# A change to a kernel

A Trainium2 kernel in raw Bass. Each change is traced through the code before it is run; then its result is given, and at the end why.

## The inputs

From the reference program:

~~~python
D_MODEL = 1024
BATCH = 1
SEQ = 256
DEPTH = 1
N_HEADS = 8
HEAD_DIM = 64
ATTN_WIDTH = N_HEADS * HEAD_DIM
IDX_HEADS = 8
IDX_DIM = 64
TOPK_MAX = 256
Q_BLOCK = 128
CONV_CH = 512
CONV_WIDTH = 31
D_FF = -(-8 * D_MODEL // (3 * 256)) * 256
N_MOD = 6
EPS = 1e-6
CHUNK = 64
N_MEM = 256
ROPE_THETA = 10000.0
NEG = -1e30
A_HEADS = 4
A_DK = 64
A_DV = 2 * A_DK
A_QK_W = A_HEADS * 2 * A_DK
A_WIDTH = A_HEADS * A_DV
B_HEADS = 8
B_DH = 64
B_WIDTH = B_HEADS * B_DH
B_LEFT_CHUNKS = 8
B_MAX_REL = 256
X_HEADS = 4
X_DH = D_MODEL // X_HEADS
D_FF_2 = -(-(8 * D_MODEL) // (3 * 256)) * 256
OFF_QA = 0
OFF_KA = OFF_QA + A_QK_W
OFF_VA = OFF_KA + A_QK_W
OFF_QB = OFF_VA + A_WIDTH
OFF_KB = OFF_QB + B_WIDTH
OFF_VB = OFF_KB + B_WIDTH
OFF_GA = OFF_VB + B_WIDTH
OFF_GB = OFF_GA + D_MODEL
IN_COLS = OFF_GB + D_MODEL
_drawn_inputs = setup_inputs
def setup_inputs(seed=0):
    out = dict(first_inputs(seed))
    for name, value in second_inputs(seed + 1).items():
        if name != "x":
            out[name + "_2"] = value
    return out
def setup_inputs(seed=0):
    import zlib
    import numpy as np
    out = dict(_drawn_inputs(seed))
    spreads = {}
    factors = {'norm_mix_g': 4.509,
     'b_dw': 6.16,
     'conv_ln_g': 8.0,
     'conv_ln_b': 8.0,
     'norm_ffn_g': 7.095,
     'lam_q1_2': 8.0,
     'lam_k1_2': 3.133,
     'rel_bias_2': 7.682,
     'norm_cross_g_2': 8.0,
     'norm_mem_g_2': 7.19,
     'lam_q2_2': 3.784,
     'lam_k2_2': 2.764,
     'norm_ffn_g_2': 8.0}
    for name, (base, spread) in spreads.items():
        noise = np.random.default_rng([zlib.crc32(name.encode()), seed]).standard_normal(out[name].shape)
        drawn = base * np.exp(spread * noise) if base else spread * noise
        out[name] = __import__('jax').numpy.asarray(drawn.astype(out[name].dtype))
    for name, factor in factors.items():
        out[name] = (out[name] * factor).astype(out[name].dtype)
    return out
~~~

## The kernel

This version passes the check below. Parts that the changes do not touch are left out, as marked.

~~~python
from contextlib import ExitStack
import concourse.bass as bass
from concourse import mybir
from concourse.alu_op_type import AluOpType as ALU
F32 = mybir.dt.float32
F32R = mybir.dt.float32r
ACT = mybir.ActivationFunctionType
AX_X = mybir.AxisListType.X
P = 128
SEQ = 256
TT = SEQ // P
D = 1024
KD = D // P
W = 512
DFF = 2816
KF = DFF // P
GW = 256
NSLAB_FF = DFF // GW
EPS = 1e-6
HEADS, DH = 8, 64
# ... lines 21 to 23 left out
CG = 4
# ... lines 25 to 33 left out
E_QA, E_KA, E_VA, E_QB, E_KB, E_VB, E_GA, E_GB = 0, 512, 1024, 1536, 2048, 2560, 3072, 4096
# ... lines 35 to 65 left out
P_IN2, U_IN2 = 139, 23
P_UA, U_UA = 179, 33
P_UB, U_UB = 183, 35
P_OUT2, U_OUT2 = 187, 37
P_CQ, U_CQ = 195, 39
P_CO, U_CO = 203, 41
P_FI2, U_FI2 = 211, 43
# ... lines 73 to 86 left out
N_MEM, N_H1, N_H2, N_FINAL1, N_M2, N_CR, N_F2, N_FINAL2 = range(8)
F_OF = {N_MEM: 0, N_H1: 1, N_H2: 2, N_M2: 3, N_CR: 4, N_F2: 5}
V_C, V_MIX, V_FFN, V_MIX2, V_CROSS, V_MEM, V_FFN2, V_CLG, V_CLB, V_BDW, V_SUB, V_ADA = \
    0, 8, 16, 24, 32, 40, 48, 56, 60, 64, 68, 69
V_ROWS = V_ADA + 48
def build(nc, a, out):
# ... lines 93 to 108 left out
    a_hi = sb("a_hi", [P, KD, SEQ], F32R)
    a_lo = sb("a_lo", [P, KD, SEQ], F32R)
# ... lines 111 to 125 left out
    def C(name, lo=0, hi=None):
        c0, c1 = cols[name]
        return const[:, c0 + lo:(c1 if hi is None else c0 + hi)]
    ident, ones, mean512 = C("ident"), C("ones"), C("mean512")
    vt = sb("vectors_T", [P, V_ROWS])
# ... lines 131 to 134 left out
    stat = sb("row_stats", [P, 64])
    d_stat = sb("component_stats", [P, 32])
# ... lines 137 to 140 left out
    xs_u = sb("scaled_rows", [P, TT, D], at=u_at)
    f_u = sb("feature_rows", [P, KD, SEQ], at=u_at + 8192)
# ... lines 143 to 153 left out
    qaT = sb("qaT", [P, CG, SEQ], at=u_at)
    kaT = sb("kaT", [P, CG, SEQ], at=u_at + 4096)
    qbT = sb("qbT", [P, CG, SEQ], at=u_at + 8192)
    kbT = sb("kbT", [P, CG, SEQ], at=u_at + 12288)
    rel_rows = sb("rel_bias_rows", [P, HEADS, SEQ], at=u_at + 16384)
    qxT = sb("qxT", [P, KD, SEQ], at=u_at)
    qx_rows = sb("qx_rows", [P, TT, D], at=u_at + 8192)
# ... lines 161 to 163 left out
    s_work = sb("masked_scores", [P, 2, 2, SEQ], at=w_at + 2048)
    p_work = sb("probabilities", [P, 2, 2, SEQ], at=w_at + 6144)
    pT = sb("probabilities_T", [P, 2, TT, P], at=w_at + 10240)
    bias_t = sb("bias_tile", [P, SEQ], at=w_at + 12288)
    relu_t = sb("relu_tile", [P, 2, SEQ], at=w_at + 6144)
    ff_act = sb("silu_rows", [P, TT, GW], at=w_at)
    ff_hid = sb("hidden_rows", [P, TT, GW], at=w_at + 2048)
# ... lines 171 to 175 left out
    bank = [nc.alloc_psum_tensor(f"bank{i}", [P, W], F32) for i in range(8)]
# ... lines 177 to 181 left out
    acc_free = [S("acc0_free"), S("acc1_free")]
# ... lines 183 to 187 left out
    nt = {k: S("norm_" + k) for k in ("sumsq", "mean", "rstd", "rows0", "rows1", "turned", "feat_act",
                                      "feat_dve", "hi", "lo")}
    out_done = S("out_done")
    class Named:
        def __init__(self):
            self.made = {}
        def __getitem__(self, name):
            if name not in self.made:
                self.made[name] = S(name)
# ... lines 197 to 210 stand in the diff
        kind, _, counts = family(tag)
        return sem[kind + "_" + name] if name in counts else sem[tag + name]
    def after(tag, name, value):
# ... lines 214 to 219 stand in the diff
    def pair_src(wt, k0, j):
        v = wt.rearrange("(k p) (h n) -> p k h n", p=P, h=2)
        return [v[:, k0:k0 + 4, h, bass.ds(j * GW, GW)] for h in range(2)]
    w2 = {n: a[n].rearrange("o k n -> (o k) n") for n in (
# ... lines 224 to 230 left out
    def _(sp):
# ... lines 232 to 240 left out
        def load(b, src, wide=None, i=0, step=0):
            if b >= RAW:
                sp.wait_ge(lo_ready, last_piece_of(b - RAW) + 1 + i * step)
            dst = raw[:, b % RAW, :]
            if wide == "small":
                dst = dst[:, 0:KD * SMALL].rearrange("p (k n) -> p k n", k=KD)
            elif wide == "pair":
                dst = dst.rearrange("p (k h n) -> p k h n", k=4, h=2)
                sp.dma_start(dst[:, :, 1, :], src[1]).then_inc(second_landed[b % RAW], 16)
                dst, src = dst[:, :, 0, :], src[0]
            elif wide == "long":
                dst = dst.rearrange("p (k n) -> p k n", k=2)
                if pair_blocks(b):
                    sp.dma_start(dst[:, 1, :], src[:, 1, :]).then_inc(second_landed[b % RAW], 16)
                    dst, src = dst[:, 0, :], src[:, 0, :]
            else:
                dst = dst.rearrange("p (k n) -> p k n", k=4)
            sp.dma_start(dst, src).then_inc(raw_landed[b % RAW], 16)
# ... lines 259 to 283 left out
        def load_ff(b, win, wout):
# ... lines 285 to 291 left out
            for j in range(3):
                load(b + j, v[:, 2 * j:2 * j + 2, :], "long")
            with sp.Fori(0, 2) as i:
# ... lines 295 to 307 stand in the diff
        for n, name in ((94, "w_out_2"), (98, "w_cq_2"), (102, "w_co_2")):
            for j in range(4):
                load(n + j, slab_src(w2[name], 4 * (j % 2), (j // 2) * W))
            if n == 94:
                sp.wait_ge(sem["final1_done"], TT)
                sp.dma_start(final_g[:], a["norm_final_g_2"].partition_broadcast(P)).then_inc(final_landed, 16)
# ... lines 314 to 319 left out
    def _(pool):
# ... lines 321 to 328 left out
        def rstd(n):
            pool.wait_ge(nt["mean"], n + 1)
            pool.tensor_tensor(stat[:, 4:6], stat[:, 2:4], C("half", 0, 2), ALU.pow).then_inc(nt["rstd"], 1)
# ... lines 332 to 343 left out
        pool.tensor_tensor(stat[:, 62:64], stat[:, 60:62], C("half", 0, TT), ALU.pow).then_inc(sem["ln_rstd"], 1)
# ... lines 345 to 351 left out
        pool.tensor_tensor(stat[:, 24:32], stat[:, 16:24], C("half", 0, 8), ALU.pow).then_inc(sem["sub_rstd"], 1)
# ... lines 353 to 356 left out
    def _(pe):
# ... lines 358 to 362 left out
        def piece(p, u, j, n, i=0, kbase=0, norm=None, ready=None, hidden=None, pair=None):
            pe.wait_ge(lo_ready, p + 1 + i * 8)
            if norm is not None:
                pe.wait_ge(nt["lo"], 4 * F_OF[norm] + j + 1)
            if ready is not None:
                pe.wait_ge(*ready)
            if j == 0 and u >= 2 and hidden is None:
                for t in range(TT):
                    pe.wait_ge(acc_free[t], u - (pair is None) + i * 2)
            elif j == 0 and hidden is not None:
                pe.wait_ge(hidden[0], hidden[1] + i * 4)
            wh = w_hi[:, p % RING, :].rearrange("p (k n) -> p k n", k=2)
            wl = w_lo[:, p % RING, :].rearrange("p (k n) -> p k n", k=2)
            for kk in range(2):
                kt = 2 * j + kk
                for t in range(TT):
                    last = mm3(bank[2 * (u % 2 if pair is None else pair) + t][:], kbase + kt, t, a_hi, a_lo,
                               wh[:, kk, :], wl[:, kk, :],
                               kt == 0, kt == 2 * n - 1)
            last.then_inc(piece_used, 1)
# ... lines 383 to 385 left out
        def turn(n, src):
            for g in range(4):
                if g == 0:
                    pe.wait_ge(nt["rows0"], F_OF[n] + 1)
                    pe.wait_ge(nt["rows1"], F_OF[n] + 1)
                for kk in range(2):
                    kt = 2 * g + kk
                    for t in range(TT):
# ... lines 394 to 399 stand in the diff
                    c = src_cols + (2 * g + kk) * P
                    for t in range(TT):
                        last = pe.transpose(bank[b0 + g][:, kk * SEQ + t * P:kk * SEQ + (t + 1) * P],
                                            src[:, t, c:c + P], ident)
# ... lines 404 to 483 left out
        def attention(tag, q, k, v_cols, pv_banks, between=None):
# ... lines 485 to 566 left out
        def feed_forward(p, u, norm, tag, gate_slot=None):
# ... lines 568 to 585 left out
            for kt in range(KF):
# ... lines 587 to 593 left out
                for t in range(TT):
                    ts = slice(t * P, (t + 1) * P)
                    for n, (lhs, w) in enumerate(((f_hi, wh), (f_hi, wl), (f_lo, wh))):
                        for c in range(2):
                            last = pe.matmul(bank[2 * t + c][:], lhs[:, kt, ts], w[:, c * W:(c + 1) * W],
# ... lines 599 to 611 stand in the diff
        turn4(0, E_QA, z, sem["t2"])
# ... lines 613 to 630 stand in the diff
            h, t = DS[n]
            pe.wait_ge(*after("d_", "mix", n + 1))
            if n >= 1:
                pe.wait_ge(*after("d_", "pT", n))
            for kt in range(t + 1):
                last = pe.transpose(bank[6][:, kt * P:(kt + 1) * P], p_work[:, n % 2, 0, kt * P:(kt + 1) * P], ident)
            last.then_inc(event("d_", "turned"), 1)
        def d_values(n):
# ... lines 639 to 645 stand in the diff
        pe.wait_ge(*after("b_", "pT", 16))
        d_scores(0)
        for n in range(len(DS)):
# ... lines 649 to 654 stand in the diff
        pe.wait_ge(sem["ya"], TT)
        turn4(4, 0, z, sem["y2_turned"])
# ... lines 657 to 669 stand in the diff
        pe.wait_ge(acc_free[1], U_CQ + 2)
        for g in range(4):
            for kk in range(2):
                kt = 2 * g + kk
# ... lines 674 to 707 left out
                x_values(n - 1)
        x_values(len(DS) - 1)
# ... lines 710 to 716 stand in the diff
        def conv(p, n=1, i=0):
            for q in range(p, p + n):
                b, half = block_of(q)
                act.wait_ge(raw_landed[b % RAW], 16 * (b // RAW + 1) + i * 16)
                if pair_blocks(b):
                    act.wait_ge(second_landed[b % RAW], 16 * pair_blocks(b) + i * 16)
                if q >= RING:
                    act.wait_ge(piece_used, q - RING + 1 + i * 8)
                m = KD * SMALL if q == P_SMALL else PIECE
                act.activation(w_hi[:, q % RING, 0:m], raw[:, b % RAW, half * PIECE:half * PIECE + m], ACT.Copy)\
# ... lines 727 to 734 stand in the diff
                    act.wait_ge(*done(t))
                act.activation(junk[:, t, :], src[:, t, :], ACT.Square, accum_out=stat[:, t:t + 1])\
                    .then_inc(nt["sumsq"], 1)
        def rows1(n, src, dst):
            act.wait_ge(nt["rstd"], n + 1)
            act.wait_ge(nt["sumsq"], TT * (n + 1))
            act.activation(dst[:, 1, :], src[:, 1, :], ACT.Copy, scale=stat[:, 5:6]).then_inc(nt["rows1"], 1)
        def features(n, f, gain, shift, between=None):
            fi = F_OF[n]
            for g in (0, 2):
                act.wait_ge(nt["turned"], 4 * fi + g + 1)
                for kk in range(2):
                    kt = 2 * g + kk
                    last = act.activation(f[:, kt, :], bank[4 + g][:, kk * SEQ:(kk + 1) * SEQ], ACT.Identity,
                                          scale=gain[:, kt:kt + 1],
                                          bias=0.0 if shift is None else shift[:, kt:kt + 1])
                last.then_inc(nt["feat_act"], 1)
            for g in range(4):
                act.wait_ge(nt["feat_dve" if g % 2 else "feat_act"], 2 * fi + g // 2 + 1)
# ... lines 754 to 759 stand in the diff
        act.wait_ge(sem["mem_landed"], 16)
        sumsq(N_MEM, mem_rows, xs_z)
        rows1(N_MEM, mem_rows, xs_z)
        act.wait_ge(sem["vec_copied"], 1)
        act.activation(stat[:, 8:16], vt[:, V_C:V_C + 8], ACT.Silu).then_inc(sem["c_act"], 1)
        features(N_MEM, f_z, vt[:, V_MEM:V_MEM + 8], None, P_CKV)
        for s in range(4):
# ... lines 767 to 777 left out
            if s == 0:
                act.wait_ge(sem["x_landed"], 16)
                sumsq(N_H1, x, xs_z)
                rows1(N_H1, x, xs_z)
        act.wait_ge(sem["gains"], 1)
        features(N_H1, f_z, gain1, modT[:, 0:8])
        conv(P_IN1, 4)
        act.wait_ge(piece_used, P_SMALL + 1)
# ... lines 786 to 803 stand in the diff
        with act.Fori(0, 2) as i:
            for s in range(2):
                conv(P_IN1 + 8 + 4 * s + 4, 4, i)
                slab_out(P_IN1 + 8 + 4 * s + 3, U_IN1 + 2 + s, s * W, ACT.Copy, i)
# ... lines 808 to 812 left out
        for n in range(TT * HEADS):
            keys = P * (n // HEADS + 1)
# ... lines 815 to 826 left out
        def softmax_steps(tag, between=None):
            for n, (h, t) in enumerate(STEPS):
                keys = P * (t + 1)
                act.wait_ge(*after(tag, "negmax", n + 1))
                if n >= 2:
                    act.wait_ge(*after(tag, "turned", n - 1))
                act.activation(p_work[:, n % 2, 0, 0:keys], s_work[:, n % 2, 0, 0:keys], ACT.Exp,
                               bias=stat[:, 34 + n % 2:35 + n % 2], accum_out=stat[:, 36 + t * 8 + h:37 + t * 8 + h])\
                    .then_inc(event(tag, "exp"), 1)
                act.wait_ge(*after(tag, "turned", n + 1))
                if n >= 2:
                    act.wait_ge(*after(tag, "pv", n - 1))
                act.activation(pT[:, n % 2, 0:t + 1, :], bank[6][:, 0:keys].rearrange("p (k n) -> p k n", k=t + 1),
                               ACT.Copy).then_inc(event(tag, "pT"), 1)
                if between is not None:
                    between(n)
# ... lines 843 to 855 left out
        for g in range(CG):
            last = act.activation(conv_in[:, g, 0:SEQ], conv_out[:, g, :], ACT.Silu,
                                  scale=vt[:, V_CLG + g:V_CLG + g + 1], bias=vt[:, V_CLB + g:V_CLB + g + 1])
# ... lines 859 to 863 left out
        def merged_hi(tag):
            for g in range(4):
                act.wait_ge(*after(tag, "merged_turned", g + 1))
                act.activation(a_hi[:, 2 * g:2 * g + 2, :], two(4 + g), ACT.Copy).then_inc(event(tag, "hi"), 1)
        merged_hi("m1_")
        conv(P_OUT1 + 4, 4)
        conv(P_FI1, 4)
# ... lines 871 to 881 stand in the diff
                act.activation(dst, two(4 + s % 2), ACT.Copy).then_inc(event(tag, "hidden_hi"), 1)
            conv(p + 4, 4)
            with act.Fori(0, 5) as i:
# ... lines 885 to 894 left out
            with act.Fori(0, 2) as i:
                conv(p + 6, 8, i)
# ... lines 897 to 913 stand in the diff
            if n >= 2:
                act.wait_ge(*after("d_", "turned", n - 1))
            for c in range(2):
                k = 2 * (n % 2) + c
                act.activation(p_work[:, n % 2, c, 0:keys], s_work[:, n % 2, c, 0:keys], ACT.Exp,
                               bias=d_stat[:, 4 + k:5 + k], accum_out=d_stat[:, 8 + k:9 + k]).then_inc(event("d_", "exp"), 1)
            act.wait_ge(*after("d_", "turned", n + 1))
            if n >= 2:
# ... lines 922 to 930 stand in the diff
        for g in range(2):
            act.wait_ge(sem["y2_turned"], 3 + g)
            act.activation(a_hi[:, 4 + 2 * g:6 + 2 * g, :], two(6 + g), ACT.Copy).then_inc(sem["y2_hi"], 1)
        conv(P_UB, 4)
        conv(P_OUT2, 4)
# ... lines 936 to 948 stand in the diff
        for n in range(8):
            h, t = n // 2, n % 2
            act.wait_ge(*after("x_", "negmax", n + 1))
            if n >= 2:
                act.wait_ge(*after("x_", "turned", n - 1))
            act.activation(p_work[:, n % 2, 0, :], bank[4 + n % 2][:, 0:SEQ], ACT.Exp, scale=1.0 / 16,
                           bias=stat[:, 34 + n % 2:35 + n % 2], accum_out=stat[:, 36 + t * 4 + h:37 + t * 4 + h])\
                .then_inc(event("x_", "exp"), 1)
            act.wait_ge(*after("x_", "turned", n + 1))
            if n >= 2:
                act.wait_ge(*after("x_", "pv", n - 1))
            act.activation(pT[:, n % 2, :, :], bank[6][:, 0:SEQ].rearrange("p (k n) -> p k n", k=2), ACT.Copy)\
                .then_inc(event("x_", "pT"), 1)
# ... lines 962 to 971 stand in the diff
        def conv(p, n=1, i=0):
            for q in range(p, p + n):
                b, half = block_of(q)
                dve.wait_ge(hi_ready, q + 1 + i * 8)
                m = KD * SMALL if q == P_SMALL else PIECE
                dve.tensor_tensor(w_lo[:, q % RING, 0:m], raw[:, b % RAW, half * PIECE:half * PIECE + m],
                                  w_hi[:, q % RING, 0:m], ALU.subtract).then_inc(lo_ready, 1)
        def two(b):
            return bank[b][:].rearrange("p (k n) -> p k n", k=2)
        def mean(n):
            dve.wait_ge(nt["sumsq"], TT * (n + 1))
            dve.tensor_scalar(stat[:, 2:4], stat[:, 0:2], 1.0 / D, EPS, ALU.mult, ALU.add).then_inc(nt["mean"], 1)
        def rows0(n, src, dst):
            dve.wait_ge(nt["rstd"], n + 1)
            dve.tensor_scalar(dst[:, 0, :], src[:, 0, :], stat[:, 4:5], None, ALU.mult).then_inc(nt["rows0"], 1)
        def features(n, f, gain, shift, between=None):
            fi = F_OF[n]
            for g in (1, 3):
                dve.wait_ge(nt["turned"], 4 * fi + g + 1)
                for kk in range(2):
                    kt = 2 * g + kk
                    ps = bank[4 + g][:, kk * SEQ:(kk + 1) * SEQ]
                    if shift is None:
                        last = dve.tensor_scalar(f[:, kt, :], ps, gain[:, kt:kt + 1], None, ALU.mult)
                    else:
                        last = dve.tensor_scalar(f[:, kt, :], ps, gain[:, kt:kt + 1], shift[:, kt:kt + 1],
                                                 ALU.mult, ALU.add)
                last.then_inc(nt["feat_dve"], 1)
            for g in range(4):
                dve.wait_ge(nt["hi"], 4 * fi + g + 1)
                ks = slice(2 * g, 2 * g + 2)
# ... lines 1003 to 1008 stand in the diff
        def ada_ops(k0, slab, slot, i=0, step=0):
            for k in (k0, k0 + 1):
# ... lines 1011 to 1057 left out
        with dve.Fori(0, 2) as i:
            for s in range(2):
                for k in range(4):
                    ada_ops(2 * k, 6 + s, ada_acc[:, bass.ds(i * 2 + (2 + s), 1), :].rearrange("p o n -> p (o n)"), i, 2)
                    conv(P_IN1 + 8 + 4 * s + 4 + k, 1, i)
        def project_slabs(p, u, c0, n):
            with dve.Fori(0, n // 2) as i:
                for s in range(2):
# ... lines 1066 to 1073 stand in the diff
            for c in range(2):
                last = dve.tensor_copy(ki2[:, t, c, :], z[:, t, C_KI:C_WI])
        last.then_inc(sem["ki_copied"], 1)
        dve.tensor_scalar(wi_s[:], z[:, :, C_WI:C_U], HEADS ** -0.5, None, ALU.mult).then_inc(sem["wi_scaled"], 1)
# ... lines 1078 to 1098 left out
        for n in range(TT * HEADS):
            t, h = n // HEADS, n % HEADS
            keys = P * (t + 1)
# ... lines 1102 to 1104 left out
            add = C("causal", SEQ - keys) if h == 0 else score[:, t, 0:keys]
# ... lines 1106 to 1125 left out
        for t in range(TT):
            keys = P * (t + 1)
# ... lines 1128 to 1145 left out
        def softmax_steps(tag, bias_of, between=None):
            for n, (h, t) in enumerate(STEPS):
                keys = P * (t + 1)
                bias = bias_of(n, h, t, keys)
                dve.wait_ge(*after(tag, "scores", n + 1))
                if n >= 2:
                    dve.wait_ge(*after(tag, "exp", n - 1))
                dve.tensor_tensor_reduce(s_work[:, n % 2, 0, 0:keys], bank[4 + n % 2][:, 0:keys], bias, DH ** -0.5,
                                         -3e38, ALU.add, ALU.max, stat[:, 32 + n % 2:33 + n % 2])\
                    .then_inc(event(tag, "max"), 1)
                dve.wait_ge(*after(tag, "max", n + 1))
                dve.tensor_scalar(stat[:, 34 + n % 2:35 + n % 2], stat[:, 32 + n % 2:33 + n % 2], -1.0, None, ALU.mult)\
                    .then_inc(event(tag, "negmax"), 1)
                if between is not None:
                    between(n)
# ... lines 1161 to 1251 left out
        dve.tensor_tensor(a_lo[:, 4:8, :], conv_in[:, :, 0:SEQ], a_hi[:, 4:8, :], ALU.subtract).then_inc(sem["conv_lo"], 1)
        gated_second(P_PC, U_PA, C_GB, "m1_")
        merged_lo("m1_")
        project_out(P_OUT1, U_OUT1, g_mix, "m1_")
# ... lines 1256 to 1267 stand in the diff
                    .then_inc(event(tag, "hidden_lo"), 1)
            conv(p + 4, 4)
            with dve.Fori(0, 5) as i:
# ... lines 1271 to 1293 left out
        def final_norm(n, landed, done):
            mean(n)
            dve.wait_ge(final_landed, landed)
            dve.wait_ge(nt["rstd"], n + 1)
            for t in range(TT):
                dve.scalar_tensor_tensor(out=x[:, t, :], in0=x[:, t, :], scalar=stat[:, 4 + t:5 + t], in1=final_g[:],
# ... lines 1300 to 1311 stand in the diff
            turned = xs_u[:, t, :].rearrange("p (h d) -> p h d", d=DH)
            cs = C("cos", t * DH, (t + 1) * DH).unsqueeze(1).to_broadcast([P, 16, DH])
            sn_lo = C("sin", t * DH, t * DH + 32).unsqueeze(1).to_broadcast([P, 16, 32])
            sn_hi = C("sin", t * DH + 32, (t + 1) * DH).unsqueeze(1).to_broadcast([P, 16, 32])
            dve.tensor_tensor(turned[:, :, 0:32], heads[:, :, 32:64], sn_lo, ALU.mult)
            dve.tensor_tensor(turned[:, :, 32:64], heads[:, :, 0:32], sn_hi, ALU.mult).then_inc(sem["rope"], 1)
# ... lines 1318 to 1332 left out
        def band_bias(n, h, t, keys):
            if t == 0:
                if n:
                    dve.wait_ge(*after("b_", "max", n))
                dve.scalar_tensor_tensor(out=bias_t[:], in0=rel_rows[:, h, ::-1], scalar=8.0, in1=C("chunk"),
                                         op0=ALU.mult, op1=ALU.add).then_inc(event("b_", "bias"), 1)
# ... lines 1339 to 1345 stand in the diff
            h, t = n // 2, n % 2
            keys = P * (t + 1)
            par = n % 2
            def d_mix(m):
# ... lines 1350 to 1357 left out
                dve.tensor_scalar(p_work[:, q, 1, 0:ks], p_work[:, q, 1, 0:ks], d_stat[:, 16 + q:17 + q], None, ALU.mult)\
                    .then_inc(event("d_", "second"), 1)
                dve.wait_ge(*after("d_", "second", m + 1))
                dve.scalar_tensor_tensor(out=p_work[:, q, 0, 0:ks], in0=p_work[:, q, 0, 0:ks],
                                         scalar=d_stat[:, 12 + 2 * q:13 + 2 * q], in1=p_work[:, q, 1, 0:ks],
                                         op0=ALU.mult, op1=ALU.subtract).then_inc(event("d_", "mix"), 1)
            dve.wait_ge(*after("d_", "scores", n + 1))
# ... lines 1365 to 1384 stand in the diff
        for t in range(TT):
            for h in range(4):
                r = z[:, t, h * P:(h + 1) * P]
                last = dve.tensor_tensor_reduce(tmp_rows[:, t, h * P:(h + 1) * P], r, r, 1.0, 0.0, ALU.mult, ALU.add,
# ... lines 1389 to 1397 left out
        for g in range(2):
            dve.wait_ge(sem["y2_turned"], g + 1)
            dve.tensor_scalar(f_u[:, 2 * g:2 * g + 2, :], two(4 + g), vt[:, V_SUB:V_SUB + 1], 1.0 - (0.8 - 0.6),
                              ALU.mult, ALU.mult).then_inc(sem["ya_feat"], 1)
        for g in range(2):
            dve.wait_ge(sem["y2_hi"], g + 1)
            dve.tensor_tensor(a_lo[:, 2 * g:2 * g + 2, :], f_u[:, 2 * g:2 * g + 2, :], a_hi[:, 2 * g:2 * g + 2, :],
                              ALU.subtract).then_inc(sem["y2_lo"], 1)
        for g in range(2):
# ... lines 1407 to 1425 stand in the diff
            dve.wait_ge(*after("x_", "scores", n + 1))
            if n >= 2:
                dve.wait_ge(*after("x_", "exp", n - 1))
            dve.tensor_reduce(stat[:, 32 + n % 2:33 + n % 2], bank[4 + n % 2][:, 0:SEQ], AX_X, ALU.max)\
                .then_inc(event("x_", "max"), 1)
            dve.wait_ge(*after("x_", "max", n + 1))
            dve.tensor_scalar(stat[:, 34 + n % 2:35 + n % 2], stat[:, 32 + n % 2:33 + n % 2], -1.0 / 16, None, ALU.mult)\
                .then_inc(event("x_", "negmax"), 1)
# ... lines 1434 to 1443 stand in the diff
        "norm_ffn_g", "w_ffn_in", "w_ffn_out", "w_ada", "b_ada", "norm_final_g", "mem_2", "norm_mix_g_2", "w_in_2",
        "lam_q1_2", "lam_k1_2", "lam_q2_2", "lam_k2_2", "subln_g_2", "rel_bias_2", "w_up_a_2", "w_up_b_2", "w_out_2",
        "norm_cross_g_2", "norm_mem_g_2", "w_cq_2", "w_ckv_2", "w_co_2", "norm_ffn_g_2", "w_gate_up_2", "w_down_2",
# ... lines 1447 to 1461 left out
~~~

## The check

Each version is built for the chip and then run in the instruction-level simulator with its race detector on. The run must end, and the outputs must be finite and agree with the reference within bounds. A version can fail by a data race, a semaphore race, a deadlock, NaN or inf, wrong values, a read of memory that it has not written, or a refusal by the build. The simulator fills memory that was never written with NaN and refuses most reads of bytes that still belong to an earlier tile.

## Change 1, to the kernel above

~~~diff
--- before.py
+++ after.py
@@ -197,14 +197,14 @@
             return self.made[name]
     sem = Named()
     FAMILIES = [("attention", ("a1_", "b_", "d_", "x_"),
-                 {n: (16, 16, 8, 8) for n in ("scores", "max", "negmax", "turned", "pT", "pv")}
-                 | {"exp": (16, 16, 16, 8), "bias": (16, 8, 0, 0), "recip": (1, 1, 16, 1)}),
+                 {n: (16, 16, 8, 8) for n in ("scores", "negmax", "turned", "pT", "pv")}
+                 | {"max": (16, 16, 16, 8), "exp": (16, 16, 16, 8), "bias": (16, 8, 0, 0), "recip": (1, 1, 16, 1)}),
                 ("projection", ("m1_", "m2_", "m3_"),
                  {n: (4, 4, 4) for n in ("merged", "merged_turned", "hi", "lo")}),
                 ("feed_forward", ("f1_", "f2_"),
                  {n: (2 * NSLAB_FF,) * 2 for n in ("silu", "hidden")}
                  | {n: (NSLAB_FF,) * 2 for n in ("hidden_turned", "hidden_hi", "hidden_lo")})]
-    D_BANKS = ((4, 5), (7, 0))
+    D_BANKS = (4, 5, 7)
     def family(tag):
         return next(f for f in FAMILIES if tag in f[1])
     def event(tag, name):
@@ -214,6 +214,8 @@
         _, tags, counts = family(tag)
         base = sum(counts[name][:tags.index(tag)]) if name in counts else 0
         return event(tag, name), base + value
+    def updated(count):
+        return lambda t: (acc_free[t], count)
     def slab_src(wt, k0, c0):
         return wt.rearrange("(k p) n -> p k n", p=P)[:, k0:k0 + 4, c0:c0 + W] if isinstance(c0, int) else \
             wt.rearrange("(k p) n -> p k n", p=P)[:, k0:k0 + 4, bass.ds(c0, W)]
@@ -295,13 +297,13 @@
                 for j in range(4):
                     load(b + 3 + j, v[:, bass.ds(i * 8 + (6 + 2 * j), 2), :], "long", i, 8)
         load_ff(37, w2["w_ffn_in"], w2["w_ffn_out"])
-        with sp.Fori(0, 5) as i:
-            for j in range(4):
-                load(70 + j, slab_src(w2["w_in_2"], 4 * (j % 2), i * (2 * W) + (j // 2) * W), None, i, 8)
         rb = a["rel_bias_2"].rearrange("o h r -> (o h) r")
         sp.wait_ge(sem["conv_lo"], 1)
         src = bass.AP(tensor=rb.tensor, offset=rb.offset + 1 + P, ap=[[1, P], [2 * SEQ + 1, HEADS], [1, SEQ]])
         sp.dma_start(rel_rows[:], src).then_inc(sem["rel_landed"], 16)
+        with sp.Fori(0, 5) as i:
+            for j in range(4):
+                load(70 + j, slab_src(w2["w_in_2"], 4 * (j % 2), i * (2 * W) + (j // 2) * W), None, i, 8)
         for n, name in ((90, "w_up_a_2"), (92, "w_up_b_2")):
             for c in range(2):
                 load(n + c, slab_src(w2[name], 0, c * W))
@@ -394,6 +396,14 @@
                         last = pe.transpose(bank[4 + g][:, kk * SEQ + t * P:kk * SEQ + (t + 1) * P],
                                             src[:, t, kt * P:(kt + 1) * P], ident)
                 last.then_inc(nt["turned"], 1)
+        def turn_x(ready):
+            for t in range(TT):
+                pe.wait_ge(*ready(t))
+                for kt in range(KD):
+                    last = pe.transpose(bank[4 + kt // 2][:, (kt % 2) * SEQ + t * P:(kt % 2) * SEQ + (t + 1) * P],
+                                        x[:, t, kt * P:(kt + 1) * P], ident)
+                    if t == TT - 1 and kt % 2:
+                        last.then_inc(nt["turned"], 1)
         def turn4(b0, src_cols, src, done, n=CG):
             for g in range((n + 1) // 2):
                 for kk in range(min(2, n - 2 * g)):
@@ -599,13 +609,13 @@
                                              start=(kt == 0 and n == 0), stop=(kt == KF - 1 and n == 2))
                 last.then_inc(piece_used, 1)
         feed_forward(P_FI1, U_FI1, N_H2, "f1_", 4)
-        turn(N_M2, xs_u)
+        turn_x(lambda t: (sem["final1_done"], t + 1))
         pe.wait_ge(nt["lo"], 4 * F_OF[N_M2] + 4)
-        with pe.Fori(0, 5) as i:
+        with pe.Fori(0, 3) as i:
             for s in range(2):
                 slab(P_IN2 + 4 * s, U_IN2 + s, i)
-        pe.wait_ge(acc_free[0], U_IN2 + 10)
-        pe.wait_ge(acc_free[1], U_IN2 + 10)
+        pe.wait_ge(acc_free[0], U_IN2 + 6)
+        pe.wait_ge(acc_free[1], U_IN2 + 6)
         turn4(4, E_QB, z, sem["t2"])
         turn4(6, E_KB, z, sem["t2"])
         pe.wait_ge(sem["rope_sum"], TT)
@@ -613,18 +623,19 @@
         turn4(2, E_KA, z, sem["t2"])
         pe.wait_ge(sem["t2_copied_act"], 4)
         pe.wait_ge(sem["t2_copied_dve"], 4)
-        attention("b_", qbT, kbT, E_VB, 0)
+        def gates(j):
+            piece(P_IN2 + 24 + j, U_IN2 + 6 + j // 4, j % 4, 4, pair=1)
+        attention("b_", qbT, kbT, E_VB, 0, gates)
         DS = [(h, t) for h in range(4) for t in range(TT)]
         def d_scores(n):
             h, t = DS[n]
             keys = P * (t + 1)
-            if n >= 2:
-                pe.wait_ge(*after("d_", "max", n - 1))
-            if n == 1:
-                pe.wait_ge(sem["yb"], TT)
             for c in range(2):
+                m = 2 * n + c
+                if m >= len(D_BANKS):
+                    pe.wait_ge(*after("d_", "max", m - len(D_BANKS) + 1))
                 half = slice(64 * c, 64 * c + 64)
-                last = pe.matmul(bank[D_BANKS[n % 2][c]][:, 0:keys], qaT[half, h, t * P:(t + 1) * P],
+                last = pe.matmul(bank[D_BANKS[m % len(D_BANKS)]][:, 0:keys], qaT[half, h, t * P:(t + 1) * P],
                                  kaT[half, h, 0:keys], start=True, stop=True)
             last.then_inc(event("d_", "scores"), 1)
         def d_turn(n):
@@ -639,7 +650,7 @@
             h, t = DS[n]
             pe.wait_ge(*after("d_", "pT", n + 1))
             for kt in range(t + 1):
-                last = pe.matmul(bank[2 + t][:, h * P:(h + 1) * P], pT[:, n % 2, kt, :],
+                last = pe.matmul(bank[t][:, h * P:(h + 1) * P], pT[:, n % 2, kt, :],
                                  z[:, kt, E_VA + h * P:E_VA + (h + 1) * P], start=(kt == 0), stop=(kt == t))
             last.then_inc(event("d_", "pv"), 1)
         pe.wait_ge(*after("b_", "max", 16))
@@ -649,6 +660,9 @@
             if n + 1 < len(DS):
                 d_scores(n + 1)
             d_turn(n)
+            gates(8 + n)
+            if n == 1:
+                pe.wait_ge(sem["yb"], TT)
             if n >= 1:
                 d_values(n - 1)
         d_values(len(DS) - 1)
@@ -657,13 +671,15 @@
         pe.wait_ge(sem["yb"], TT)
         pe.wait_ge(*after("d_", "pT", 8))
         turn4(6, W, z, sem["y2_turned"])
+        for t in range(TT):
+            pe.wait_ge(acc_free[t], U_UA)
         for c in range(2):
             half_columns(P_UA, U_UA, c, (sem["y2_lo"], 2), 0)
         for c in range(2):
             half_columns(P_UB, U_UB, c, (sem["y2_lo"], 4), 4)
         turn_merged("m2_")
         project(P_OUT2, U_OUT2, "m2_")
-        turn(N_CR, xs_u)
+        turn_x(updated(U_OUT2 + 2))
         for s in range(2):
             slab(P_CQ + 4 * s, U_CQ + s, 0, (N_CR) if s == 0 else None)
         pe.wait_ge(acc_free[0], U_CQ + 2)
@@ -710,7 +726,7 @@
         pe.wait_ge(*after("x_", "pT", 8))
         turn_merged("m3_")
         project(P_CO, U_CO, "m3_")
-        turn(N_F2, xs_u)
+        turn_x(updated(U_CO + 2))
         feed_forward(P_FI2, U_FI2, N_F2, "f2_")
     @block.scalar
     def _(act):
@@ -727,8 +743,6 @@
                     .then_inc(hi_ready, 1)
         def two(b):
             return bank[b][:].rearrange("p (k n) -> p k n", k=2)
-        def updated(count):
-            return lambda t: (acc_free[t], count)
         def sumsq(n, src, junk, done=None):
             for t in range(TT):
                 if done is not None:
@@ -754,6 +768,15 @@
                 act.activation(a_hi[:, 2 * g:2 * g + 2, :], f[:, 2 * g:2 * g + 2, :], ACT.Copy).then_inc(nt["hi"], 1)
                 if between is not None:
                     conv(between + g)
+        def features_x(n, gain):
+            fi = F_OF[n]
+            for g in range(4):
+                act.wait_ge(nt["turned"], 4 * fi + g + 1)
+                for kk in range(2):
+                    kt = 2 * g + kk
+                    last = act.activation(a_hi[:, kt, :], bank[4 + g][:, kk * SEQ:(kk + 1) * SEQ], ACT.Copy,
+                                          scale=gain[:, kt:kt + 1])
+                last.then_inc(nt["hi"], 1)
         def copy_pair(done, n, dst, b, copied):
             act.wait_ge(done, n)
             act.activation(dst, two(b), ACT.Copy).then_inc(copied, 1)
@@ -786,18 +809,19 @@
         for t in range(TT):
             act.activation(z[:, t, C_KI:C_U], bank[2 * (U_SMALL % 2) + t][:, 0:SMALL], ACT.Copy)\
                 .then_inc(acc_free[t], 1)
-        def slab_out(p, u, c, func, i=0, pair=None):
+        def slab_out(p, u, c, func, i=0, pair=None, scaled=False):
             act.wait_ge(piece_used, p + 1 + i * 8)
             for t in range(TT):
                 act.activation(z[:, t, bass.ds(i * (2 * W) + c, W)] if not isinstance(i, int) else z[:, t, c:c + W],
-                               bank[2 * (u % 2 if pair is None else pair) + t][:], func).then_inc(acc_free[t], 1)
+                               bank[2 * (u % 2 if pair is None else pair) + t][:], func,
+                               scale=stat[:, 4 + t:5 + t] if scaled else 1.0).then_inc(acc_free[t], 1)
         def project_slabs(p, u, c0, n):
             with act.Fori(0, n // 2) as i:
                 for s in range(2):
                     conv(p + 4 * s + 4, 4, i)
                     act.wait_ge(piece_used, p + 4 * s + 4 + i * 8)
                     act.activation(z[:, 0, bass.ds(i * (2 * W) + (c0 + s * W), W)], bank[2 * ((u + s) % 2)][:],
-                                   ACT.Copy).then_inc(acc_free[0], 1)
+                                   ACT.Copy, scale=stat[:, 4:5]).then_inc(acc_free[0], 1)
         for s in range(2):
             conv(P_IN1 + 4 * s + 4, 4)
             slab_out(P_IN1 + 4 * s + 3, U_IN1 + s, C_U + s * W, ACT.Sigmoid if s else ACT.Copy)
@@ -871,11 +895,12 @@
         sumsq(N_H2, x, xs_u, updated(U_OUT1 + 2))
         rows1(N_H2, x, xs_u)
         features(N_H2, f_u, gain2, modT[:, 24:32])
-        def feed_forward(p, u, tag, following):
+        def feed_forward(p, u, tag, following, scaled=False):
             def silu(s, i=0):
                 act.wait_ge(piece_used, p + 4 * s + 4 + i * 8)
                 for t in range(TT):
-                    act.activation(ff_act[:, t, :], bank[2 * ((u + s) % 2) + t][:, 0:GW], ACT.Silu)\
+                    act.activation(ff_act[:, t, :], bank[2 * ((u + s) % 2) + t][:, 0:GW], ACT.Silu,
+                                   scale=stat[:, 4 + t:5 + t] if scaled else 1.0)\
                         .then_inc(event(tag, "silu"), 1)
             def hidden_hi(s, dst, i=0):
                 act.wait_ge(*after(tag, "hidden_turned", s + 1 + i * 2))
@@ -897,17 +922,24 @@
             conv(p + KF, following)
         feed_forward(P_FI1, U_FI1, "f1_", 4)
         sumsq(N_FINAL1, x, xs_u, updated(U_FI1 + 2))
+        features_x(N_M2, vt[:, V_MIX2:V_MIX2 + 8])
         sumsq(N_M2, x, xs_u, lambda t: (sem["final1_done"], t + 1))
-        rows1(N_M2, x, xs_u)
-        features(N_M2, f_u, vt[:, V_MIX2:V_MIX2 + 8], None)
-        project_slabs(P_IN2, U_IN2, 0, 10)
+        act.wait_ge(nt["rstd"], N_M2 + 1)
+        project_slabs(P_IN2, U_IN2, 0, 6)
         copy_pair(sem["t2"], 1, qbT[:, 0:2, :], 4, sem["t2_copied_act"])
         copy_pair(sem["t2"], 3, kbT[:, 0:2, :], 6, sem["t2_copied_act"])
         act.wait_ge(sem["lam_dots"], 2)
         act.activation(stat[:, 56:58], stat[:, 54:56], ACT.Exp).then_inc(sem["lam_exp"], 1)
         copy_pair(sem["t2"], 5, qaT[:, 0:2, :], 0, sem["t2_copied_act"])
         copy_pair(sem["t2"], 7, kaT[:, 0:2, :], 2, sem["t2_copied_act"])
-        softmax_steps("b_")
+        def gates(n):
+            if n >= 2 and n % 2 == 0:
+                conv(P_IN2 + 28 + (n - 2) // 2)
+            if n == 8:
+                slab_out(P_IN2 + 27, U_IN2 + 6, E_GA, ACT.Sigmoid, pair=1, scaled=True)
+        softmax_steps("b_", gates)
+        conv(P_IN2 + 35)
+        slab_out(P_IN2 + 31, U_IN2 + 7, E_GA + W, ACT.Sigmoid, pair=1, scaled=True)
         for n in range(8):
             keys = P * (n % 2 + 1)
             act.wait_ge(*after("d_", "negmax", n + 1))
@@ -922,9 +954,12 @@
                 act.wait_ge(*after("d_", "pv", n - 1))
             act.activation(pT[:, n % 2, 0:n % 2 + 1, :], bank[6][:, 0:keys].rearrange("p (k n) -> p k n", k=n % 2 + 1),
                            ACT.Copy).then_inc(event("d_", "pT"), 1)
-        for t in range(TT):
-            act.activation(z[:, t, E_GA:E_GA + 2 * D], z[:, t, E_GA:E_GA + 2 * D], ACT.Sigmoid)\
-                .then_inc(sem["sig_gates2"], 1)
+            if n >= 1:
+                conv(P_IN2 + 35 + n)
+            if n == 4:
+                slab_out(P_IN2 + 35, U_IN2 + 8, E_GB, ACT.Sigmoid, pair=1, scaled=True)
+        conv(P_IN2 + 43)
+        slab_out(P_IN2 + 39, U_IN2 + 9, E_GB + W, ACT.Sigmoid, pair=1, scaled=True)
         for g in range(2):
             act.wait_ge(sem["ya_feat"], g + 1)
             act.activation(a_hi[:, 2 * g:2 * g + 2, :], f_u[:, 2 * g:2 * g + 2, :], ACT.Copy).then_inc(sem["y2_hi"], 1)
@@ -936,13 +971,14 @@
         merged_hi("m2_")
         conv(P_OUT2 + 4, 4)
         conv(P_CQ, 4)
+        features_x(N_CR, vt[:, V_CROSS:V_CROSS + 8])
         sumsq(N_CR, x, xs_u, updated(U_OUT2 + 2))
-        rows1(N_CR, x, xs_u)
-        features(N_CR, f_u, vt[:, V_CROSS:V_CROSS + 8], None)
+        act.wait_ge(nt["rstd"], N_CR + 1)
         for s in range(2):
             conv(P_CQ + 4 + 4 * s, 4)
             act.wait_ge(piece_used, P_CQ + 4 * s + 4)
-            act.activation(qx_rows[:, 0, s * W:(s + 1) * W], bank[2 * ((U_CQ + s) % 2)][:], ACT.Copy)\
+            act.activation(qx_rows[:, 0, s * W:(s + 1) * W], bank[2 * ((U_CQ + s) % 2)][:], ACT.Copy,
+                           scale=stat[:, 4:5])\
                 .then_inc(acc_free[0], 1)
         for g in (0, 2):
             copy_pair(sem["qx_turned"], g + 1, qxT[:, 2 * g:2 * g + 2, :], 4 + g, sem["qx_copied_act"])
@@ -962,10 +998,10 @@
         merged_hi("m3_")
         conv(P_CO + 4, 4)
         conv(P_FI2, 4)
+        features_x(N_F2, vt[:, V_FFN2:V_FFN2 + 8])
         sumsq(N_F2, x, xs_u, updated(U_CO + 2))
-        rows1(N_F2, x, xs_u)
-        features(N_F2, f_u, vt[:, V_FFN2:V_FFN2 + 8], None)
-        feed_forward(P_FI2, U_FI2, "f2_", 0)
+        act.wait_ge(nt["rstd"], N_F2 + 1)
+        feed_forward(P_FI2, U_FI2, "f2_", 0, True)
         sumsq(N_FINAL2, x, xs_u, updated(U_FI2 + 2))
     @block.vector
     def _(dve):
@@ -1003,6 +1039,17 @@
                 dve.tensor_tensor(a_lo[:, ks, :], f[:, ks, :], a_hi[:, ks, :], ALU.subtract).then_inc(nt["lo"], 1)
                 if between is not None:
                     conv(between + g)
+        def features_x(n, gain):
+            fi = F_OF[n]
+            for g in range(4):
+                dve.wait_ge(nt["hi"], 4 * fi + g + 1)
+                for kk in range(2):
+                    kt = 2 * g + kk
+                    last = dve.scalar_tensor_tensor(out=a_lo[:, kt, :], in0=bank[4 + g][:, kk * SEQ:(kk + 1) * SEQ],
+                                                    scalar=gain[:, kt:kt + 1], in1=a_hi[:, kt, :],
+                                                    op0=ALU.mult, op1=ALU.subtract)
+                last.then_inc(nt["lo"], 1)
+            mean(n)
         def copy_pair(done, n, dst, b, copied):
             dve.wait_ge(done, n)
             dve.tensor_copy(dst, two(b)).then_inc(copied, 1)
@@ -1066,8 +1113,8 @@
                     for k in range(4):
                         conv(p + 4 * s + 4 + k, 1, i)
                     dve.wait_ge(piece_used, p + 4 * s + 4 + i * 8)
-                    dve.tensor_copy(z[:, 1, bass.ds(i * (2 * W) + (c0 + s * W), W)], bank[2 * ((u + s) % 2) + 1][:])\
-                        .then_inc(acc_free[1], 1)
+                    dve.tensor_scalar(z[:, 1, bass.ds(i * (2 * W) + (c0 + s * W), W)], bank[2 * ((u + s) % 2) + 1][:],
+                                      stat[:, 5:6], None, ALU.mult).then_inc(acc_free[1], 1)
         dve.wait_ge(acc_free[0], U_SMALL + 1)
         dve.wait_ge(acc_free[1], U_SMALL + 1)
         for t in range(TT):
@@ -1256,12 +1303,17 @@
         mean(N_H2)
         rows0(N_H2, x, xs_u)
         features(N_H2, f_u, gain2, modT[:, 24:32])
-        def feed_forward(p, u, tag, gate, following, ada=None):
+        def feed_forward(p, u, tag, gate, following, ada=None, scaled=False):
             def hidden(s, i=0):
                 for t in range(TT):
                     dve.wait_ge(*after(tag, "silu", TT * s + t + 1 + i * 4))
-                    dve.tensor_tensor(ff_hid[:, t, :], bank[2 * ((u + s) % 2) + t][:, GW:2 * GW], ff_act[:, t, :],
-                                      ALU.mult).then_inc(event(tag, "hidden"), 1)
+                    up = bank[2 * ((u + s) % 2) + t][:, GW:2 * GW]
+                    if scaled:
+                        o = dve.scalar_tensor_tensor(out=ff_hid[:, t, :], in0=up, scalar=stat[:, 4 + t:5 + t],
+                                                     in1=ff_act[:, t, :], op0=ALU.mult, op1=ALU.mult)
+                    else:
+                        o = dve.tensor_tensor(ff_hid[:, t, :], up, ff_act[:, t, :], ALU.mult)
+                    o.then_inc(event(tag, "hidden"), 1)
             def hidden_lo(s, ks, i=0):
                 dve.wait_ge(*after(tag, "hidden_hi", s + 1 + i * 2))
                 dve.tensor_tensor(f_lo[:, ks, :], two(4 + s % 2), f_hi[:, ks, :], ALU.subtract)\
@@ -1300,12 +1352,11 @@
                                          op0=ALU.mult, op1=ALU.mult).then_inc(done, 1)
         feed_forward(P_FI1, U_FI1, "f1_", g_ffn, 4, 10)
         final_norm(N_FINAL1, 16, sem["final1_done"])
-        mean(N_M2)
-        rows0(N_M2, x, xs_u)
-        features(N_M2, f_u, vt[:, V_MIX2:V_MIX2 + 8], None)
-        project_slabs(P_IN2, U_IN2, 0, 10)
-        dve.wait_ge(acc_free[0], U_IN2 + 10)
-        dve.wait_ge(acc_free[1], U_IN2 + 10)
+        features_x(N_M2, vt[:, V_MIX2:V_MIX2 + 8])
+        dve.wait_ge(nt["rstd"], N_M2 + 1)
+        project_slabs(P_IN2, U_IN2, 0, 6)
+        dve.wait_ge(acc_free[0], U_IN2 + 6)
+        dve.wait_ge(acc_free[1], U_IN2 + 6)
         step = 0
         for t in range(TT):
             heads = z[:, t, E_QA:E_VA].rearrange("p (h d) -> p h d", d=DH)
@@ -1339,7 +1390,11 @@
                 dve.wait_ge(*after("b_", "bias", h + 1))
             return bias_t[:, SEQ - keys:]
         dve.wait_ge(sem["rel_landed"], 16)
-        softmax_steps("b_", band_bias)
+        def gate_weights(n):
+            if n >= 3 and n % 2:
+                conv(P_IN2 + 28 + (n - 3) // 2)
+        softmax_steps("b_", band_bias, gate_weights)
+        conv(P_IN2 + 35)
         head_outputs("b_", 16, HEADS, lambda t: [t], y2_rows, sem["yb"])
         dve.wait_ge(sem["lambda"], 1)
         for n in range(8):
@@ -1365,20 +1420,22 @@
             if n >= 2:
                 dve.wait_ge(*after("d_", "exp", 2 * (n - 1)))
             for c in range(2):
-                last = dve.tensor_tensor_reduce(s_work[:, par, c, 0:keys], bank[D_BANKS[par][c]][:, 0:keys],
-                                                C("chunk", SEQ - keys), DH ** -0.5, -3e38, ALU.add, ALU.max,
-                                                d_stat[:, 2 * par + c:2 * par + c + 1])
-            last.then_inc(event("d_", "max"), 1)
-            dve.wait_ge(*after("d_", "max", n + 1))
+                dve.tensor_tensor_reduce(s_work[:, par, c, 0:keys], bank[D_BANKS[(2 * n + c) % len(D_BANKS)]][:, 0:keys],
+                                         C("chunk", SEQ - keys), DH ** -0.5, -3e38, ALU.add, ALU.max,
+                                         d_stat[:, 2 * par + c:2 * par + c + 1]).then_inc(event("d_", "max"), 1)
+            dve.wait_ge(*after("d_", "max", 2 * n + 2))
             dve.tensor_scalar(d_stat[:, 4 + 2 * par:6 + 2 * par], d_stat[:, 2 * par:2 * par + 2], -1.0, None, ALU.mult)\
                 .then_inc(event("d_", "negmax"), 1)
             if n >= 1:
                 d_mix(n - 1)
+            if n >= 2:
+                conv(P_IN2 + 34 + n)
         d_mix(7)
+        conv(P_IN2 + 42, 2)
         dve.wait_ge(*after("d_", "pv", 8))
         for t in range(TT):
             for h in range(4):
-                ps = bank[2 + t][:, h * P:(h + 1) * P]
+                ps = bank[t][:, h * P:(h + 1) * P]
                 last = dve.tensor_copy(z[:, t, h * P:(h + 1) * P], ps)
             last.then_inc(sem["ya_rows"], 1)
         dve.wait_ge(sem["ya_rows"], TT)
@@ -1407,19 +1464,20 @@
             dve.wait_ge(sem["y2_hi"], 3 + g)
             dve.tensor_tensor(a_lo[:, 4 + 2 * g:6 + 2 * g, :], two(6 + g), a_hi[:, 4 + 2 * g:6 + 2 * g, :],
                               ALU.subtract).then_inc(sem["y2_lo"], 1)
-        dve.wait_ge(sem["sig_gates2"], TT)
+        for t in range(TT):
+            dve.wait_ge(acc_free[t], U_IN2 + 10)
         for c in range(2):
             gated_first(P_UA, P_UB, U_UA, c, E_GA)
         gated_second(P_UB, U_UA, E_GB, "m2_")
         merged_lo("m2_")
         project_out(P_OUT2, U_OUT2, None, "m2_")
-        mean(N_CR)
-        rows0(N_CR, x, xs_u)
-        features(N_CR, f_u, vt[:, V_CROSS:V_CROSS + 8], None)
+        features_x(N_CR, vt[:, V_CROSS:V_CROSS + 8])
+        dve.wait_ge(nt["rstd"], N_CR + 1)
         for s in range(2):
             conv(P_CQ + 4 + 4 * s, 4)
             dve.wait_ge(piece_used, P_CQ + 4 * s + 4)
-            dve.tensor_copy(qx_rows[:, 1, s * W:(s + 1) * W], bank[2 * ((U_CQ + s) % 2) + 1][:]).then_inc(acc_free[1], 1)
+            dve.tensor_scalar(qx_rows[:, 1, s * W:(s + 1) * W], bank[2 * ((U_CQ + s) % 2) + 1][:], stat[:, 5:6], None,
+                              ALU.mult).then_inc(acc_free[1], 1)
         for g in (1, 3):
             copy_pair(sem["qx_turned"], g + 1, qxT[:, 2 * g:2 * g + 2, :], 4 + g, sem["qx_copied_dve"])
         for n in range(8):
@@ -1434,10 +1492,9 @@
         head_outputs("x_", 8, 4, lambda t: [t, 2 + t], merged, event("m3_", "merged"))
         merged_lo("m3_")
         project_out(P_CO, U_CO, None, "m3_")
-        mean(N_F2)
-        rows0(N_F2, x, xs_u)
-        features(N_F2, f_u, vt[:, V_FFN2:V_FFN2 + 8], None)
-        feed_forward(P_FI2, U_FI2, "f2_", None, 0)
+        features_x(N_F2, vt[:, V_FFN2:V_FFN2 + 8])
+        dve.wait_ge(nt["rstd"], N_F2 + 1)
+        feed_forward(P_FI2, U_FI2, "f2_", None, 0, scaled=True)
         final_norm(N_FINAL2, 32, sem["result"])
     ctx.close()
 _INS = ["x", "c", "norm_mix_g", "w_in", "w_dw", "b_dw", "conv_ln_g", "conv_ln_b", "w_attn_proj", "w_conv_proj", "w_out",
~~~

### Trace

1. Inventory in diff order.
- Event table: `max` becomes (16,16,16,8). `D_BANKS` becomes (4,5,7). `updated` moves to the shared scope.
- SP: the `rel_rows` DMA moves ahead of blocks 70..89.
- PE: `turn_x` transposes raw `x` into banks 4..7. The first projection loop shrinks to 6 slabs. `gates(j)` runs pieces P_IN2+24+j into banks 2,3. d_ scores rotate over three banks, d_ values move to banks 0,1, and there is an `acc_free` wait before U_UA.
- ACT and DVE: `features_x` fills `a_hi`/`a_lo` from unscaled rows. `stat[:,4:6]` is applied to outputs. Gate conversions and drains are interleaved. `sig_gates2` goes.
- Cross attention and FFN 2 get the same late scaling.

2. Algebra. Before, rows were scaled by rstd, transposed, then multiplied by gain. Now `a_hi + a_lo = gain * x^T`, and each output row t is multiplied by `stat[:, 4 + t]`. A row factor commutes with the contraction. The three changed norms had `shift` None, so no shift is lost. Gates use Sigmoid with scale, FFN uses Silu with scale on the gate, and the up half gets its own factor. ScalarE computes func(scale*in+bias), so scale comes before the function. Values agree.

3. Counters of `turn_x`. It increments `turned` for odd kt at t=1, four times per norm. For N_M2 (F_OF 3) these are 13..16, which `features_x` awaits as 4*3+g+1. `hi` and `lo` advance by four too. `rows0`, `rows1`, `feat_act` and `feat_dve` stop after N_H2, and later printed users of them are gone.

4. Are banks 4..7 free when `turn_x` starts, now that the rows waits are gone? N_M2 waits for `final1_done`, emitted by DVE after its `hidden_lo` reads, each of which waited for `hidden_hi`. N_CR and N_F2 wait for `acc_free` at U+2, behind a projection that consumed `lo` of the merged tiles, itself behind `hi`. ACT and DVE have both left the banks. ACT then reads bank 4+g before DVE does (`nt["hi"]`), while PE may be writing only a later bank.

5. `x` readiness: `sumsq` already used `updated(U_OUT2 + 2)` for the same rows, and N_M2 uses `final1_done` t+1. Cycle check at N_M2: ACT issues sumsq(N_FINAL1) before `features_x`; DVE finishes `final_norm`, PE turns, ACT writes hi, DVE writes lo, then `mean(N_M2)` awaits 10 sums, which ACT issues after its `features_x`. No cycle. N_CR and N_F2 follow that order.

6. Does `stat[:,4:6]` survive until the last gate drain? Pool overwrites it for N_CR only after `mean(N_CR)`. DVE gets there after `acc_free[t] >= U_IN2+10`, which includes ACT's four scaled drains. N_M2's value replaces N_FINAL1's only after `final1_done` of both rows. FINAL2's mean waits for sums behind all FFN hidden work.

7. Operands. `scalar_tensor_tensor` takes one PSUM tensor, one SBUF tensor and an SBUF pointer scalar, so the single PSUM tensor input rule holds; output is 4-byte SBUF. ACT.Copy with a pointer scale already stood in `rows1`.

8. Piece arithmetic. Six slabs convert through P_IN2+27 (i=2, s=1). ACT in b_: n=2,4..14 gives 28..34, then 35. d_: n=1..7 gives 36..42, then 43. DVE: n=3..15 odd gives 28..34, then 35; d_ n=2..7 gives 36..41, then 42,43. Both reach P_IN2+43 = P_UA+3, where the old ten-slab loop ended.

9. Drains and unit numbers. `piece` with pair set waits for acc_free >= u. gates(0): U_IN2+6, provided by the six slabs; banks 2,3 also held kaT transposes, closed by `t2_copied_act`/`t2_copied_dve` at 4. gates(4) needs +7, drained by ACT at b_ n=8. That requires gates(3) before PE needs ACT's step 9, and gates(4) after turn 8. The call rate of `between` in `attention` is left out. gates(8+n) later implies eight calls there, and one call per two steps would fit.

10. d_ schedule. PE n=0: d_scores(1) uses m=2 (bank 7, no wait) and m=3 (bank 4, max 1). DVE n=0 supplies max 1 and 2. gates(8) needs +8, from ACT after `conv(P_IN2 + 35)`, which depends on no d_ step. Middle: DVE n=4 does d_mix(3), then conv 38, awaiting ACT n=3; that needs turned 4, given by PE after mix 4, already issued, and pv 2, from d_values(1) at PE n=2. gates(12) at PE n=4 needs ACT's n=4 drain, which needs turned 5 (before gates(12)) and gates(11). Last: gates(15) needs lo of piece 39, made at DVE n=5; `conv(P_IN2 + 42, 2)` follows d_mix(7), so ACT n=7 can finish.

11. Score banks. m=4 waits max 2 (m=1, bank 5), m=5 waits max 3 (m=2, bank 7). m=15 (bank 4) waits max 13 (m=12, bank 4). DVE reads index (2n+c)%3, equal to PE's. `negmax` waits for 2n+2. The x_ base moves to 48 through `after`.

12. d_ values in banks 0,1: these held b_ pv. PE waits for `yb` at n==1 before d_values(0). The old `yb` wait guarded score bank 0, now unused by scores. Final reads use `bank[t]`.

13. Do gates still see their features? `a_hi[:, 0:4]` is next written by ACT after its last drain, which waits for piece_used P_IN2+40. DVE's `a_lo` follows `y2_hi`. `z` gate columns are read by DVE after `acc_free` U_IN2+10, replacing `sig_gates2`.

14. acc_free[1] gets DVE increments to +6 and ACT increments afterwards. ACT's first follows piece_used of gates that PE issued after awaiting +6. PE's chain to them also passes `rope_sum`, after DVE's +6 wait. No mixed increments.

15. The `rel_rows` DMA now starts near the end of FFN 1, gated by `conv_lo` and the loads before it. Bytes u_at+16384..24576 lie outside `xs_u` and `f_u`. Moving it is needed: the later loads now depend on b_ steps, which need `rel_landed`. Where `f_hi` and `f_lo` lie is left out, so an overlap cannot be shown. The wait kept on `conv_lo` names the last occupant its author intended.

16. Weighing. No printed line gives a race, cycle or wrong factor. The riskiest new access is the earlier `rel_rows` write, ordered by `sp.wait_ge(sem["conv_lo"], 1)`; next is the unseen `between` cadence. The forecast is a pass.

Verdict before the run: it passes the check (chance of passing: 77 in 100).

### Result

The version passed the check.

## Why change 1 passed

A near version deadlocked:

~~~text
DeadlockException: Deadlock detected!
simulate(): machine quiescent with 22 timeline(s) still parked — deadlock:
  core 0 I-2723: parked on SemWait { wait: SyncWait { sync_type: semaphore, id: 157, ant_name: Some("attention_exp"), wait_mode: sem_ge_imm, wait_value: Some(17), wait_reg: None }, receive_overhead_ns: 29 }
  core 0 I-5140: parked on SemWait { wait: SyncWait { sync_type: semaphore, id: 194, ant_name: Some("attention_negmax"), wait_mode: sem_ge_imm, wait_value: Some(17), wait_reg: None }, receive_overhead_ns: 8 }
[cut]
~~~

From that version to this one:

~~~diff
--- before.py
+++ after.py
@@ -298,11 +298,11 @@
                     load(b + 3 + j, v[:, bass.ds(i * 8 + (6 + 2 * j), 2), :], "long", i, 8)
         load_ff(37, w2["w_ffn_in"], w2["w_ffn_out"])
-        with sp.Fori(0, 5) as i:
-            for j in range(4):
-                load(70 + j, slab_src(w2["w_in_2"], 4 * (j % 2), i * (2 * W) + (j // 2) * W), None, i, 8)
         rb = a["rel_bias_2"].rearrange("o h r -> (o h) r")
         sp.wait_ge(sem["conv_lo"], 1)
         src = bass.AP(tensor=rb.tensor, offset=rb.offset + 1 + P, ap=[[1, P], [2 * SEQ + 1, HEADS], [1, SEQ]])
         sp.dma_start(rel_rows[:], src).then_inc(sem["rel_landed"], 16)
+        with sp.Fori(0, 5) as i:
+            for j in range(4):
+                load(70 + j, slab_src(w2["w_in_2"], 4 * (j % 2), i * (2 * W) + (j // 2) * W), None, i, 8)
         for n, name in ((90, "w_up_a_2"), (92, "w_up_b_2")):
             for c in range(2):
~~~

The place that could most easily have broken is the SP queue. The last twelve pieces of `w_in_2` (gate weights, `P_IN2 + 28` to `P_IN2 + 39`) and the four after them, from `P_UA`, are now converted inside or just after the `b_` and `d_` steps. `load` waits on `lo_ready` for the piece whose `raw` slot it reuses, so late trips of `load(70 + j, ...)` wait for DVE conversions inside those steps. DVE enters `softmax_steps("b_", ...)` only after `dve.wait_ge(sem["rel_landed"], 16)`.

In the near version the `rel_rows` DMA stood after that loop: SP waits for `lo_ready`, DVE waits for `rel_landed`, and the DMA that would raise it is never issued. The message fits. `attention_negmax` 17 and `attention_exp` 17 are 16 from `a1_` plus the first `b_` event, which ACT and PE await; DVE never produced the first negmax. The DVE and SP parks are cut, so those two are likely rather than named.

Here the DMA is issued first, behind `sp.wait_ge(sem["conv_lo"], 1)`. The kernel before the change could keep the old order because `project_slabs(P_IN2, U_IN2, 0, 10)` converted every gate piece before the `rel_landed` wait. The deciding rule comes from the code: one queue runs in order, and a wait blocks everything behind it. `RAW` is not printed, but blocks 84 to 89 carry gate pieces, so a depth of at most 5 closes the cycle.

On a chip. No chip run of this version is shown, and a pass in the simulator leaves that open.

The trace in hindsight. Step 15 decided it: it says the later loads "now depend on b_ steps, which need `rel_landed`", which is the near version's cycle, though only in one sentence and without running the loads by hand. 

Step 9 rested on the left-out body of `attention` for the rate of `between`; the pass settles that this rate does not stall in the simulator. Step 15 rested on the left-out places of `f_hi` and `f_lo`, and took the `conv_lo` wait as covering the last occupant. The pass settles for the simulator that the earlier write to `rel_rows` met no race or wrong data.

To carry over. When weight conversions are moved behind a wait for a DMA, check that this DMA stands on its issuing queue ahead of every load whose slot wait needs those conversions.
